# A change to a kernel

A Trainium2 kernel in Tile for eight cores. Each change is traced through the code before it is run; then its result is given, and at the end why.

## The inputs

From the reference program:

~~~python
D_MODEL = 2048
BATCH = 1
SEQ = 256
DEPTH = 1
N_HEADS = 8
HEAD_DIM = 128
V_HEAD_DIM = 2 * HEAD_DIM
QK_WIDTH = N_HEADS * 2 * HEAD_DIM
ATTN_WIDTH = N_HEADS * V_HEAD_DIM
ROPE_THETA = 10000.0
Q_BLOCK = 128
SUBLN_EPS = 1e-5
LAMBDA_STD = 0.1
CONV_CH = D_MODEL
CONV_WIDTH = 31
LN_EPS = 1e-5
D_FF = 4 * D_MODEL
NORM_EPS = 1e-6
NEG_INF = -1e30
IN_WIDTH = 2 * QK_WIDTH + ATTN_WIDTH + 2 * CONV_CH + 2 * D_MODEL
SPLITS = (QK_WIDTH, 2 * QK_WIDTH, 2 * QK_WIDTH + ATTN_WIDTH,
          2 * QK_WIDTH + ATTN_WIDTH + 2 * CONV_CH,
          2 * QK_WIDTH + ATTN_WIDTH + 2 * CONV_CH + D_MODEL)
kernel_name = 'hybrid_diffattn_conformer_gated'
_first_inputs = setup_float32
_narrow_inputs = setup_float32
~~~

The reference program's inputs, by name, type and shape, before any split over the cores:

~~~text
x: bfloat16 [1, 256, 2048]
pre_mix_gain: bfloat16 [1, 2048]
w_in: bfloat16 [1, 2048, 14336]
lambda_q1: bfloat16 [1, 128]
lambda_k1: bfloat16 [1, 128]
lambda_q2: bfloat16 [1, 128]
lambda_k2: bfloat16 [1, 128]
subln_gain: bfloat16 [1, 256]
glu_bias: bfloat16 [1, 4096]
dw_kernel: bfloat16 [1, 31, 2048]
dw_bias: bfloat16 [1, 2048]
conv_ln_gain: bfloat16 [1, 2048]
conv_ln_bias: bfloat16 [1, 2048]
w_conv_out: bfloat16 [1, 2048, 2048]
b_conv_out: bfloat16 [1, 2048]
w_out: bfloat16 [1, 2048, 2048]
post_mix_gain: bfloat16 [1, 2048]
pre_ff_gain: bfloat16 [1, 2048]
w_ff1: bfloat16 [1, 2048, 8192]
w_ff2: bfloat16 [1, 8192, 2048]
post_ff_gain: bfloat16 [1, 2048]
~~~

## The kernel

This version passes the check below. Parts that the changes do not touch are left out, as marked.

~~~python
import contextlib
import numpy as np
import ml_dtypes
import concourse.bass as bass
from concourse import mybir
ALL = ("core_a", "core_b", "hbm")
F32 = mybir.dt.float32
F32R = mybir.dt.float32r
BF = mybir.dt.bfloat16
AF = mybir.ActivationFunctionType
OP = mybir.AluOpType
AX = mybir.AxisListType
GROUPS = [list(range(8))]
def input_shard_spec():
    return {
        "conv_ln_gain": (None, ALL),
        "conv_ln_bias": (None, ALL),
        "b_conv_out": (None, ALL),
        "dw_kernel": (None, None, ALL),
        "dw_bias": (None, ALL),
        "w_conv_out": (None, None, ALL),
        "w_out": (None, None, ALL),
        "w_ff1": (None, None, ALL),
        "w_ff2": (None, ALL, None),
    }
def kernel(tc, ins, outs):
    nc = tc.nc
    V, S, T, G = nc.vector, nc.scalar, nc.tensor, nc.gpsimd
# ... lines 29 to 39 left out
    with contextlib.ExitStack() as st:
        cst = st.enter_context(tc.sbuf_pool(name="cst", bufs=1))
# ... lines 42 to 45 left out
        psB = st.enter_context(tc.psum_pool(name="psB", bufs=4))
        st.enter_context(tc.manual_schedule(engines={mybir.EngineType.PE, mybir.EngineType.SP}))
        SLOT = {"xr": 0, "w_cv": 1, "w_cg": 2, "w_q": 3, "dia0": 4, "dia1": 5, "w_k": 6, "w_v": 7, "w_ga": 8, "w_gc": 9,
# ... lines 49 to 52 left out
        def w8(name, cols=4096):
            return ring.tile([128, cols], BF, name=name, offset=int(SLOT[name] * 8192))
        sent, hold = [], []
        def load(out, in_, depth=None, small=False):
            depth = depth or (6 if len(sent) < 16 else 4)
            i = nc.sync.dma_start(out=out, in_=in_)
            if not small and len(sent) >= depth:
                tc.add_manual_dep(i.ins, sent[-depth].ins.name,
                                  mybir.DependencyInfo(mybir.DependencyClass.Sync, mybir.DependencyReason.DATA),
                                  reason="bounded load queue")
            while hold:
                tc.add_manual_dep(i.ins, hold.pop().ins.name,
# ... lines 65 to 68 left out
        ident = cst.tile([128, 128], BF, name="ident")
        ident = ident[:]
        wtile = cst.tile([128, 128], BF, name="wtile")
        V.memset(wtile[:], 1.0)
        G.affine_select(ident, wtile[:], pattern=[[1, 128]], compare_op=OP.is_equal, fill=0.0, base=0, channel_multiplier=-1)
        vrowA = cst.tile([16, 2, 128], BF, name="vrowA")
# ... lines 75 to 80 left out
        wdw = cst.tile([8, 4, 256], BF, name="wdw")
# ... lines 82 to 84 left out
        def in_piece(nm, t, i, step):
            v = t[:].rearrange("p (c n) -> p c n", c=16)
            load(out=v[:, i * step:(i + 1) * step, :],
                              in_=wsrc[:, i * step:(i + 1) * step, bass.ds(pid * 256 + widx[nm] * 2048, 256)])
            return v
        def load_in(nm, pieces=4):
            t = w8("w_" + nm)
            for i in range(pieces):
                v = in_piece(nm, t, i, 16 // pieces)
            return v
        def load_x(i):
            load(out=xr[:, :, 512 * i:512 * i + 512], in_=xsrc[:, :, 512 * i:512 * i + 512])
# ... lines 97 to 108 left out
        vrowB = cst.tile([32, 128], BF, name="vrowB")
        pidg = G.partition_id()
        def own(nm, row, off=0):
            G.dma_start(out=vrowB[row:row + 2, :], in_=ins[nm][0, bass.ds(pidg * 256 + off, 256)].rearrange("(c p) -> c p", p=128))
# ... lines 113 to 119 left out
        rp = cst.tile([128, 512], F32, name="rp")
# ... lines 121 to 124 left out
        negm = cst.tile([128, 128], BF, name="negm")
# ... lines 126 to 128 left out
        lamr = cst.tile([1, 4, 128], BF, name="lamr")
# ... lines 130 to 136 left out
        w["gc"] = wgc[:].rearrange("p (c n) -> p c n", c=16)
        def load_w(nm, src, cols, pieces=4):
            t = w8(nm)
            n = 4096 // cols
            v = t[:].rearrange("p (c n) -> p c n", n=cols)
            s = max(1, n // pieces)
            cp = 1024 if n < pieces else cols
            for i in range(0, n, s):
                for c0 in range(0, cols, cp):
                    load(out=v[:, i:i + s, c0:c0 + cp], in_=src[:, i:i + s, c0:c0 + cp])
            return v
# ... lines 148 to 154 left out
        blk32 = cst.tile([128, 128], F32, name="blk32")
        permT = cst.tile([128, 135], BF, name="permT")
        xrow = cst.tile([128, 2, 256], BF, name="xrow")
        gpostB = cst.tile([128, 256], BF, name="gpostB")
        gpfB = cst.tile([128, 256], BF, name="gpfB")
        def piece(dst, src):
            return lambda: load(out=dst, in_=src)
        def ff1_piece(i, j):
            def go():
                if j == 0:
                    ff1.append(w8(f"ff1_{i}")[:].rearrange("p (c n) -> p c n", n=1024))
                load(out=ff1[i][:, j:j + 1, :], in_=ff1s[:, 4 * i + j:4 * i + j + 1, :])
            return go
        def ff2_piece(i, c):
            def go():
                if c == 0:
                    ff2.append(w8(f"ff2_{i}")[:].rearrange("p (c n) -> p c n", n=512))
                load(out=ff2[i][:, c:c + 2, :], in_=ff2s[:, c:c + 2, 512 * i:512 * i + 512])
            return go
        def tabs():
            load(out=blk32[:], in_=tab_blk[:], small=True)
            load(out=permT[:], in_=tab_perm[:], small=True)
            for h in range(2):
                load(out=xrow[:, h, :], in_=ins["x"][0, bass.ds(pid * 16 + 128 * h, 16), :].rearrange("r (g c) -> (r g) c", c=256), small=True)
            load(out=gpostB[:], in_=ins["post_mix_gain"][0].rearrange("(o g c) -> o g c", o=1, c=256).broadcast_to([16, 8, 256]), small=True)
            load(out=gpfB[:], in_=ins["post_ff_gain"][0].rearrange("(o g c) -> o g c", o=1, c=256).broadcast_to([16, 8, 256]), small=True)
        todo = [lambda i=i: in_piece("ga", wga, i, 4) for i in range(2, 4)]
        todo += [lambda i=i: in_piece("gc", wgc, i, 4) for i in range(4)]
        todo += [piece(wco[:, i:i + 4, :], wcos[:, i:i + 4, :]) for i in range(0, 16, 4)]
        todo += [piece(wout[:, i:i + 4, :], wouts[:, i:i + 4, :]) for i in range(0, 16, 4)]
        todo += [ff1_piece(i, j) for i in range(4) for j in range(4)]
        todo += [ff2_piece(0, c) for c in range(0, 8, 2)] + [tabs]
        todo += [ff2_piece(i, c) for i in range(1, 4) for c in range(0, 8, 2)]
        def pump(n, gate=None):
            if gate is not None:
                hold.append(gate)
            for _ in range(min(n, len(todo))):
                todo.pop(0)()
        eye32 = cst.tile([128, 128], F32, name="eye32")
        V.tensor_copy(eye32[:], ident)
        eye32 = eye32[:]
        ones32 = cst.tile([128, 128], F32, name="ones32")
        G.memset(ones32[:], 1.0)
        onesr = cst.tile([128, 128], F32R, name="onesr")
        G.tensor_copy(onesr[:], ones32[:])
        onesr = onesr[:]
        eps6 = cst.tile([128, 1], F32, name="eps6")
        G.memset(eps6[:], 1e-6)
        onec = cst.tile([128, 1], BF, name="onec")
        V.memset(onec[:], 1.0 / 2048)
        onec = onec[:]
        half = cst.tile([128, 8], F32, name="nhalf")
        V.memset(half[:], -0.5)
        cpad = cst.tile([128, 2, 287], BF, name="cpad")
        V.memset(cpad[:, :, 0:31], 0.0)
        id4 = cst.tile([128, 32], BF, name="id4")
        with nc.allow_low_precision("sum of one 1 and three 0"):
            V.tensor_reduce(id4[:], ident.rearrange("p (c m) -> p m c", c=4), AX.X, OP.add)
        def rsqrt(out, in_, n):
            return G.tensor_tensor(out, in_, half[:, 0:n], OP.pow)
        def rsqrt_act(out, in_, **kw):
            S.activation(out, in_, AF.Abs_reciprocal_sqrt, **kw)
        def diag(cols):
            dg = wk.tile([128, 2, 128], F32R, name="dg", tag="dg", bufs=2)
            for i, c in enumerate(cols):
                if isinstance(c, tuple):
                    V.tensor_scalar(dg[:, i, :], eye32, c[0], c[1], OP.mult, OP.mult)
                else:
                    last = V.tensor_scalar(dg[:, i, :], eye32, c, None, OP.mult)
                    if len(last_copy) == 2:
                        last_copy.append(last)
            return dg[:, 0:len(cols), :]
        def bcast(dst_ps, dg):
            T.matmul(dst_ps, lhsT=onesr, rhs=dg, start=True, stop=True)
        def warm(n):
            wp = psB.tile([128, 512], F32, name="wp", tag="pb")
            for i in range(n):
                T.matmul(wp[:].rearrange("p (a b) -> p a b", b=128), lhsT=wtile[:], rhs=wtile[:].rearrange("p (o b) -> p o b", o=1).broadcast_to([128, 4, 128]), start=True, stop=True)
        warm(5)
        xss = cst.tile([128, 2, 4], F32, name="xss")
        junk = cst.tile([128, 512], BF, name="junk")
        uT = cst.tile([128, 16, 256], BF, name="uT")
        xg2 = cst.tile([128, 16, 256], BF, name="xg2")
        gA = cst.tile([128, 32], F32, name="gA")
        g_pre, g_ff = gA[:, 0:16], gA[:, 16:32]
        pts = []
        def xpose(q, mid=None):
            n = 2
            pt = psB.tile([128, 4, 256], BF, name="pt", tag="pb")
            for c in range(4):
                if c == 2 and mid:
                    mid()
                for t in range(2):
                    T.transpose(pt[:, c, 128 * t:128 * t + 128], xr[:, t, 512 * q + 128 * c:512 * q + 128 * c + 128], ident)
            for c in range(0, 4, n):
                V.tensor_tensor(uT[:, 4 * q + c:4 * q + c + n, :], pt[:, c:c + n, :],
                                g_pre[:, 4 * q + c:4 * q + c + n].rearrange("p (c o) -> p c o", o=1).broadcast_to([128, n, 256]), OP.mult)
            pts.append(pt)
        last_copy = [None]
        def xcopy(q):
            for c in range(4):
                last_copy[0] = S.activation(xg2[:, 4 * q + c, :], pts[q][:, c, :], AF.Copy, scale=g_ff[:, 4 * q + c:4 * q + c + 1])
        def xsq(q):
            for t in range(2):
                S.activation(junk[:], xr[:, t, 512 * q:512 * q + 512], AF.Square, accum_out=xss[:, t, q:q + 1])
        def u_(c):
            return uT[:, c, :]
        def proj(wv, act, name, lo=0, hi=256, mid=None):
            p = psA.tile([128, 2, 256], F32, name=name, tag="pa")
            for c in range(16):
                if mid and c in mid:
                    mid[c]()
                for t in range(2):
                    T.matmul(p[:, t, lo:hi], lhsT=wv[:, c, 128 * t:128 * t + 128], rhs=act(c),
                             start=(c == 0 and t == 0), stop=(c == 15), skip_group_check=True)
            return p
        def gains(i):
            pgA = psB.tile([128, 16], BF, name="pgA", tag="pb")
            T.transpose(pgA[:], vrowA[:, i, :], ident[0:16, 0:16])
            (S.copy if i else V.tensor_copy)(gA[:, 16 * i:16 * i + 16], pgA[:])
        act_order = contextlib.ExitStack()
        act_order.enter_context(tc.manual_schedule(engines={mybir.EngineType.Activation, mybir.EngineType.DVE}))
        xpose(0, lambda: gains(0))
        xsq(0)
        dw4 = cst.tile([128, 8, 8], BF, name="dw4")
# ... lines 280 to 286 left out
        def taps():
            pd = psA.tile([128, 8, 8], F32, name="pd", tag="pa")
            for b in range(8):
                for q in range(4):
                    T.matmul(pd[32 * q:32 * q + 32, b, :], lhsT=wdw[:, q, 32 * b:32 * b + 32], rhs=ident[0:8, 0:8], start=True, stop=True, skip_group_check=True)
            pds.append(pd)
        def dw4_copy():
            V.tensor_scalar(dw4[:], pds[0][:], 0.5, None, OP.mult)
        def mid8():
            taps()
            xpose(3)
            dw4_copy()
            xsq(3)
            xcopy(1)
            xcopy(2)
            xcopy(3)
            act_order.close()
        def mid4():
            xpose(2)
            xsq(2)
        pcv = proj(w["cv"], u_, "pcv", mid={3: mid4, 8: mid8})
        vT_ = cst.tile([128, 18], F32, name="vT_")
        cc = cst.tile([128, 10], F32, name="ccols")
# ... lines 310 to 312 left out
        rB = cst.tile([128, 256], F32, name="rB")
        cosr, sinr = cosb, sinb
        rstdc = cst.tile([128, 2], F32, name="rstdc")
        def cg4():
            pgB = psB.tile([128, 32], BF, name="pgB", tag="pb")
            T.transpose(pgB[:, 0:18], vrowB[0:18, :], ident[0:18, 0:18])
            V.tensor_copy(vT_[:], pgB[:, 0:18])
            V.tensor_scalar(cc[:, 0:2], vT_[:, 2:4], 0.5, None, OP.mult)
            V.tensor_scalar(cc[:, 2:6], vT_[:, 4:8], 0.5, None, OP.mult)
            V.tensor_scalar(cc[:, 6:8], vT_[:, 12:14], 0.4, None, OP.mult)
            V.tensor_tensor(cc[:, 8:10], vT_[:, 14:16], vT_[:, 16:18], OP.mult)
        def cg12():
            rstd = cst.tile([128, 2, 2], F32, name="rstd")
            G.tensor_tensor(rstd[:], xss[:, :, 0:2], xss[:, :, 2:4], OP.add)
            G.tensor_tensor(rstd[:, :, 0], rstd[:, :, 0], rstd[:, :, 1], OP.add)
            G.tensor_scalar(rstd[:, :, 1], rstd[:, :, 0], 1.0 / 2048, 1e-6, OP.mult, OP.add)
            last_copy.append(rsqrt(rstdc[:], rstd[:, :, 1], 2))
            dgs["u"] = diag([rstdc[:, t:t + 1] for t in range(2)])
        dgs = {}
        def cg14():
            pr = psB.tile([128, 256], F32, name="pr", tag="pb")
            bcast(pr[:].rearrange("p (t s) -> p t s", t=2), dgs["u"])
            V.tensor_copy(rB[:], pr[:])
        pcg = proj(w["cg"], u_, "pcg", mid={0: cg12, 7: cg4, 10: cg14})
        b_val, b_co, dwb = vT_[:, 0:2], vT_[:, 8:10], vT_[:, 10:12]
        hb_gate, hln_g, hln_b, sub4, ggo = cc[:, 0:2], cc[:, 2:4], cc[:, 4:6], cc[:, 6:8], cc[:, 8:10]
        def two(ap, n=256):
            return ap.rearrange("p (o s) -> p o s", o=1).broadcast_to([128, 2, n])
        for b in range(4, 8):
            with tc.issue_after(last_copy[1].ins):
                G.tensor_tensor(W4[:, b], id4[:].rearrange("p (o m) -> p o m", o=1).broadcast_to([128, 8, 32]),
                                dw4[:, b, :].rearrange("p (g o) -> p g o", o=1).broadcast_to([128, 8, 32]), OP.mult)
        zv = wk.tile([128, 2, 256], F32, name="zv", tag="zz")
        zg = wk.tile([128, 2, 256], F32, name="zg", tag="zz")
        zgi = V.tensor_tensor(zg[:], pcg[:], two(rB[:]), OP.mult)
        with tc.issue_after(zgi.ins):
            V.tensor_tensor(zv[:], pcv[:], two(rB[:]), OP.mult)
        for t in range(2):
            V.tensor_scalar(zv[:, t, :], zv[:, t, :], b_val[:, t:t + 1], None, OP.add)
        sg = wk.tile([128, 2, 256], F32, name="sg", tag="sg")
        for t in range(2):
            S.activation(sg[:, t, :], zg[:, t, :], AF.Tanh, scale=0.5, bias=hb_gate[:, t:t + 1])
        for t in range(2):
            cpi = V.scalar_tensor_tensor(cpad[:, t, 31:287], sg[:, t, :], 1.0, zv[:, t, :], OP.add, OP.mult)
        def rope(p, o, name, lo, hi):
            n = hi - lo
            a = wk.tile([128, 2, 256], F32, name=name + "a", tag="zz")
            b = wk.tile([128, 2, 256], F32, name=name + "b", tag="zz2")
            V.tensor_tensor(a[:, :, 0:n], p[:, :, lo:hi], two(cosr[:, lo:hi], n), OP.mult)
            for i, j in [(0, 64), (64, 0)]:
                V.tensor_tensor(b[i:i + 64, :, 0:n], p[j:j + 64, :, lo:hi],
                                sinr[i:i + 64, lo:hi].rearrange("p (o s) -> p o s", o=1).broadcast_to([64, 2, n]), OP.mult)
            V.tensor_tensor(o[:, :, lo:hi], a[:, :, 0:n], b[:, :, 0:n], OP.add)
        spi = []
        def spread():
            x4 = X4.rearrange("p (t c) n -> p t c n", t=2)
            for i in range(16):
                q, c = i % 4, i // 4
                e = "VSGVVVSVGVVSVGVV"[i]
                o, z = x4[32 * q:32 * q + 32, :, c, :], cpad[32 * c:32 * c + 32, :, 28 + q:284 + q]
                if e == "S":
                    S.activation(o, z, AF.Copy)
                elif e == "G":
                    G.tensor_copy(o, z)
                else:
                    spi.append(V.tensor_copy(o, z))
        qT = cst.tile([128, 2, 256], BF, name="qT")
        kT = cst.tile([128, 2, 256], BF, name="kT")
        spread()
        with tc.issue_after(spi[-1].ins):
            V.tensor_tensor(rp[0:64].rearrange("p (i s) -> p i s", i=2), rp[0:64].rearrange("p (i s) -> p i s", i=2),
                            rB[0:64].rearrange("p (o s) -> p o s", o=1).broadcast_to([64, 2, 256]), OP.mult)
            V.tensor_copy(rp[64:128], rp[0:64])
            V.tensor_scalar(rp[0:64, 256:512], rp[0:64, 256:512], -1.0, None, OP.mult)
        pq = proj(w["q"], u_, "pq")
        lam = cst.tile([1, 8], F32, name="lam")
        lj = cst.tile([1, 2, 128], F32, name="lj")
        with tc.issue_after(spi[-1].ins):
            for i in range(2):
                V.tensor_tensor(lj[:, i, :], lamr[:, 2 * i, :], lamr[:, 2 * i + 1, :], OP.mult)
        V.reduce_sum(lam[:, 0:2], lj[:], axis=AX.X)
        S.activation(lam[:, 2:4], lam[:, 0:2], AF.Exp)
        V.tensor_tensor(lam[:, 4:5], lam[:, 3:4], lam[:, 2:3], OP.subtract)
        V.tensor_scalar(lam[:, 4:5], lam[:, 4:5], -0.2, None, OP.add)
        lamc = cst.tile([128, 1], F32, name="lamc")
        neglam = lamc[:]
        def lam_all():
            plam = psB.tile([128, 1], F32, name="plam", tag="pb")
            T.matmul(plam[:], lhsT=ones32[0:1, :], rhs=lam[0:1, 4:5], start=True, stop=True)
            V.tensor_copy(lamc[:], plam[:])
        rope(pq, qT, "q", 0, 256)
        scl = float(128 ** -0.5)
        aT = cst.tile([128, 384], BF, name="aT")
        ma = cst.tile([128, 2, 256], F32, name="ma")
        P = cst.tile([128, 2, 256], F32, name="P")
        gate = {"ga": cst.tile([128, 2, 256], F32, name="gga"), "gc": cst.tile([128, 2, 256], F32, name="ggc")}
        att = {}
        def scores(b):
            nk = 128 * (b + 1)
            ps = psB.tile([128, 2, 256], F32, name="ps", tag="pb")
            for m in range(2):
                T.matmul(ps[:, m, 0:nk], lhsT=qT[:, m, 128 * b:128 * b + 128], rhs=kT[:, m, 0:nk], start=(m == 0), stop=False, skip_group_check=True)
                T.matmul(ps[:, m, nk - 128:nk], lhsT=ident, rhs=negm, start=False, stop=True, skip_group_check=True)
            att["s%d" % b] = ps
        def maxes(b):
            nk = 128 * (b + 1)
            ps = att["s%d" % b]
            mx = wk.tile([128, 2], F32, name="mx", tag="mx")
            V.reduce_max(mx[:], ps[:, :, 0:nk], axis=AX.X)
            V.tensor_scalar(mx[:], mx[:], -scl, None, OP.mult)
            att["s%d" % b] = ps, mx
        def exps(b):
            nk = 128 * (b + 1)
            ps, mx = att["s%d" % b]
            p = wk.tile([128, 2, 256], F32, name="p", tag="p")
            l = wk.tile([128, 2], F32, name="l", tag="l")
            for m in range(2):
                S.activation(p[:, m, 0:nk], ps[:, m, 0:nk], AF.Exp, scale=scl, bias=mx[:, m:m + 1], accum_out=l[:, m:m + 1])
            att["s%d" % b] = p, l
        def softmax(b):
            nk = 128 * (b + 1)
            p, l = att["s%d" % b]
            r = wk.tile([128, 2], F32, name="r", tag="r")
            V.reciprocal(r[:], l[:])
            V.tensor_tensor(r[:, 1:2], r[:, 1:2], neglam, OP.mult)
            att["s%d" % b] = p, r
        def softmax_b(b):
            nk = 128 * (b + 1)
            p, r = att["s%d" % b]
            a = wk.tile([128, 256], BF, name="a", tag="a")
            V.tensor_scalar(p[:, 1, 0:nk], p[:, 1, 0:nk], r[:, 1:2], None, OP.mult)
            V.scalar_tensor_tensor(a[:, 0:nk], p[:, 0, 0:nk], r[:, 0:1], p[:, 1, 0:nk], OP.mult, OP.add)
            att[b] = a
        def atrans(b):
            nk = 128 * (b + 1)
            pat = psB.tile([128, 256], BF, name="pat", tag="pb")
            for kb in range(b + 1):
                T.transpose(pat[:, 128 * kb:128 * kb + 128], att[b][:, 128 * kb:128 * kb + 128], ident)
            S.activation(aT[:, 128 * b:128 * b + nk], pat[:, 0:nk], AF.Copy)
        def aout(b):
            po = psB.tile([128, 256], F32, name="po", tag="pb")
            for kb in range(b + 1):
                T.matmul(po[:], lhsT=aT[:, 128 * b + 128 * kb:128 * b + 128 * kb + 128], rhs=vS[:, kb, :], start=(kb == 0), stop=(kb == b))
            oss = wk.tile([128, 2], F32, name="oss", tag="oss")
            S.activation(junk[:, 0:256], po[:], AF.Square, accum_out=oss[:, 0:1])
            G.tensor_scalar(oss[:, 0:1], oss[:, 0:1], 1.0 / 256, 1e-5, OP.mult, OP.add)
            rsqrt(oss[:, 1:2], oss[:, 0:1], 1)
            att["o%d" % b] = po, oss
        def aout_b(b):
            po, oss = att["o%d" % b]
            on = wk.tile([128, 256], BF, name="on", tag="on")
            S.activation(on[:], po[:], AF.Copy, scale=oss[:, 1:2])
            att["o%d" % b] = on
        def otrans(b):
            pot = psB.tile([128, 2, 128], BF, name="pot", tag="pb")
            on = att["o%d" % b]
            for t in range(2):
                T.transpose(pot[:, t, :], on[:, 128 * t:128 * t + 128], ident)
            lo, hi = 128 * b, 128 * b + 128
            V.tensor_tensor(ma[:, :, lo:hi], gate["ga"][:, :, lo:hi], pot[:], OP.mult)
        st.enter_context(tc.manual_schedule(engines={mybir.EngineType.DVE, mybir.EngineType.Activation}))
        cr = cst.tile([128, 2, 256], BF, name="cr")
        csq = cst.tile([128, 2, 256], BF, name="csq")
        ldg = {}
        def conv():
            for t in range(2):
                pc = psB.tile([128, 256], F32, name="pc", tag="pb")
                for g in range(7, -1, -1):
                    z = 28 - 4 * g
                    for c in range(4):
                        T.matmul(pc[32 * c:32 * c + 32, z:], lhsT=W4[:, 4 * t + c, g, :], rhs=X4[:, 4 * t + c, 0:256 - z],
                                 start=(g == 7), stop=(g == 0), skip_group_check=True)
                S.activation(cr[:, t, :], pc[:], AF.Identity, bias=dwb[:, t:t + 1])
                S.activation(csq[:, t, :], pc[:], AF.Square, bias=dwb[:, t:t + 1])
        lall = xch.tile([128, 8, 4], F32, name="lall")
        def ln_stats():
            pst = psB.tile([128, 4], F32, name="pst", tag="pb")
            for h in range(2):
                for s_, src in enumerate([cr, csq]):
                    for t in range(2):
                        T.matmul(pst[:, 2 * s_ + h:2 * s_ + h + 1], lhsT=src[:, t, 128 * h:128 * h + 128], rhs=onec, start=(t == 0), stop=(t == 1))
            lst = cst.tile([128, 4], F32, name="lst")
            gate_i = S.copy(lst[:], pst[:])
            with tc.collective(replica_groups=GROUPS, shared_outs=[lall[:]], sems=1, stream="ln") as col:
                n = col.remote_dma_broadcast_einops(lall[:], lst[:], remote_sem=col.sems[0], repeat="R p f -> S p R f")
                col.wait_inc(col.sems[0], n, acquire=[lall[:]])
            return gate_i
        lnv = cst.tile([128, 12], F32, name="lnv")
        def ln_var():
            V.tensor_reduce(lnv[:, 0:4], lall[:].rearrange("p r f -> p f r"), AX.X, OP.add)
            V.tensor_tensor(lnv[:, 4:6], lnv[:, 0:2], lnv[:, 0:2], OP.mult)
            V.tensor_tensor(lnv[:, 6:8], lnv[:, 2:4], lnv[:, 4:6], OP.subtract)
            V.tensor_scalar(lnv[:, 8:10], lnv[:, 6:8], 0.0, 1e-5, OP.max, OP.add)
            rsqrt(lnv[:, 10:12], lnv[:, 8:10], 2)
        def ln_diag(h):
            r = lnv[:, 10 + h:11 + h]
            ldg[h] = diag([r, (r, lnv[:, h:h + 1])])
        cs = cst.tile([128, 2, 2, 128], BF, name="cs")
        call = {}
        def ln_bcast(h):
            plr = psB.tile([128, 2, 128], F32, name="plr", tag="pb")
            bcast(plr[:], ldg[h])
            return plr
        def ln_norm(h, plr):
            rs = slice(128 * h, 128 * h + 128)
            cn = wk.tile([128, 2, 128], F32, name="cn", tag="zz")
            V.tensor_tensor(cn[:], cr[:, :, rs], plr[:, 0:1, :].broadcast_to([128, 2, 128]), OP.mult)
            V.tensor_tensor(cn[:], cn[:], plr[:, 1:2, :].broadcast_to([128, 2, 128]), OP.subtract)
            return cn
        def ln_tanh(h, cn):
            cth = wk.tile([128, 2, 128], F32, name="cth", tag="sg")
            for t in range(2):
                S.activation(cth[:, t, :], cn[:, t, :], AF.Tanh, scale=hln_g[:, t:t + 1], bias=hln_b[:, t:t + 1])
            return cth
        lnch = {}
        def ln_ch(h, cn):
            ch = wk.tile([128, 2, 128], F32, name="ch", tag="zz2")
            for t in range(2):
                if h:
                    S.activation(ch[:, t, :], cn[:, t, :], AF.Identity, scale=hln_g[:, t:t + 1], bias=hln_b[:, t:t + 1])
                else:
                    V.tensor_scalar(ch[:, t, :], cn[:, t, :], hln_g[:, t:t + 1], hln_b[:, t:t + 1], OP.mult, OP.add)
            lnch[h] = ch
        def ln_silu(h, cn, cth, mid=None):
            ch = lnch[h]
            if mid:
                mid()
            i = V.scalar_tensor_tensor(cs[:, h], cth[:], 1.0, ch[:], OP.add, OP.mult)
            call[h] = gather("call" + "AB"[h], cs[:, h], "c%d" % h)
            return i
        def gather(nm, src, stream):
            dst = w8(nm, 2048)[:].rearrange("p (r t c) -> p r t c", t=2, r=8)
            with tc.collective(replica_groups=GROUPS, shared_outs=[dst], sems=1, stream=stream) as col:
                n = col.remote_dma_broadcast_einops(dst, src, remote_sem=col.sems[0], repeat="R p t f -> S p R t f")
                col.wait_inc(col.sems[0], n, acquire=[dst])
            return dst
        def gate_evict(nm, p, lo, hi, base=0):
            z = wk.tile([128, 2, 256], F32, name="z" + nm, tag="zz")
            V.tensor_tensor(z[:, :, lo:hi], p[:, :, lo - base:hi - base], two(rB[:, lo:hi], hi - lo), OP.mult)
            S.activation(gate[nm][:, :, lo:hi], z[:, :, lo:hi], AF.Tanh, scale=0.5)
        def u_half(h):
            return lambda c: uT[:, c, 128 * h:128 * h + 128]
        def cat(tl):
            return lambda c: tl[:, c // 2, c % 2, :]
        def ga_evict(h, p):
            gate_evict("ga", p, 128 * h, 128 * h + 128, 128 * h)
        def ga_scale(h):
            lo, hi = 128 * h, 128 * h + 128
            for t in range(2):
                S.activation(gate["ga"][:, t, lo:hi], gate["ga"][:, t, lo:hi], AF.Identity, scale=sub4[:, t:t + 1], bias=sub4[:, t:t + 1])
        def gc_evict(h, p):
            gate_evict("gc", p, 128 * h, 128 * h + 128, 128 * h)
        def gc_scale(h):
            lo, hi = 128 * h, 128 * h + 128
            S.activation(P[:, :, lo:hi], gate["gc"][:, :, lo:hi], AF.Copy, scale=0.5, bias=0.5)
        mT = cst.tile([128, 2, 2, 128], BF, name="mT")
        mall = {}
        def conv_out(h, mid=None):
            lo, hi = 128 * h, 128 * h + 128
            pco = proj(wco, cat(call[h]), "pco", 0, 128, mid=mid)
            mc = wk.tile([128, 2, 128], F32, name="mc", tag="zz2")
            for t in range(2):
                V.scalar_tensor_tensor(mc[:, t, :], pco[:, t, 0:128], b_co[:, t:t + 1], P[:, t, lo:hi], OP.add, OP.mult)
            i = V.tensor_tensor(mT[:, h], mc[:], ma[:, :, lo:hi], OP.add)
            mall[h] = gather("mall" + "AB"[h], mT[:, h], "m%d" % h)
            return i
        yT = cst.tile([128, 2, 2, 128], BF, name="yT")
        yg = cst.tile([128, 2, 2, 128], BF, name="yg")
        ysall, yall, ydg = {}, {}, {}
        ysq_ = {}
        def w_out(h, mid=None, after=None):
            py = proj(wout, cat(mall[h]), "py", 0, 128, mid=mid)
            ysq = wk.tile([128, 2, 128], BF, name="ysq", tag="ysq")
            S.activation(ysq[:], py[:, :, 0:128], AF.Square)
            if after:
                after()
            for t in range(2):
                V.tensor_scalar(yg[:, h, t, :], py[:, t, 0:128], ggo[:, t:t + 1], None, OP.mult)
            S.activation(yT[:, h], py[:, :, 0:128], AF.Copy)
            ysq_[h] = ysq
        def w_stat(h):
            ysq = ysq_[h]
            pys = psB.tile([128, 1], F32, name="pys", tag="pb")
            for t in range(2):
                T.matmul(pys[:], lhsT=ysq[:, t, :], rhs=onec, start=(t == 0), stop=(t == 1))
            yst = wk.tile([128, 1], F32, name="yst", tag="yst")
            i = V.tensor_copy(yst[:], pys[:])
            dst = w8("yall" + "AB"[h], 2048)[:].rearrange("p (r t c) -> p r t c", t=2, r=8)
            ysall[h] = xch.tile([128, 8, 1], F32, name="ysall%d" % h)
            with tc.collective(replica_groups=GROUPS, shared_outs=[dst, ysall[h][:]], sems=2, stream="y%d" % h) as col:
                n2 = col.remote_dma_broadcast_einops(ysall[h][:], yst[:], remote_sem=col.sems[1], repeat="R p f -> S p R f")
                n = col.remote_dma_broadcast_einops(dst, yg[:, h], remote_sem=col.sems[0], repeat="R p t f -> S p R t f")
                col.wait_inc(col.sems[1], n2, acquire=[ysall[h][:]])
                col.wait_inc(col.sems[0], n, acquire=[dst])
            yall[h] = dst
            return i
        def y_sum(h):
            ysum = wk.tile([128, 2], F32, name="ysum", tag="ysum")
            V.tensor_reduce(ysum[:, 0:1], ysall[h][:].rearrange("p r f -> p f r"), AX.X, OP.add)
            if h:
                rsqrt_act(ysum[:, 1:2], ysum[:, 0:1], bias=eps6[:])
            else:
                V.tensor_scalar(ysum[:, 0:1], ysum[:, 0:1], 1e-6, None, OP.add)
                rsqrt(ysum[:, 1:2], ysum[:, 0:1], 1)
            ydg[h] = ysum
        def y_diag(h):
            ydg[h] = diag([ydg[h][:, 1:2]])
        def y_bcast(h):
            pa_ = psB.tile([128, 128], F32, name="pa_", tag="pb")
            bcast(pa_[:].rearrange("p (o s) -> p o s", o=1), ydg[h])
            return pa_
        def ff_in(h, pa_, groups=[(0, 1), (1, 1), (2, 2), (4, 2), (6, 2)]):
            lo, hi = 128 * h, 128 * h + 128
            for r0, n in groups:
                tt = wk.tile([128, 4, 128], BF, name="tt", tag="tt", bufs=2)
                V.tensor_tensor(tt[:, 0:2 * n, :], yall[h][:, r0:r0 + n].rearrange("p r t c -> p (r t) c"),
                                pa_[:].rearrange("p (o s) -> p o s", o=1).broadcast_to([128, 2 * n, 128]), OP.mult)
                xs = xg2[:, 2 * r0:2 * r0 + 2 * n, lo:hi]
                V.tensor_tensor(xs, tt[:, 0:2 * n, :], xs, OP.add)
        fT = cst.tile([128, 8, 256], BF, name="fT")
        def ff1_evict(h, i, pf):
            lo, hi = 128 * h, 128 * h + 128
            for k in range(0, 4, 2):
                rl = wk.tile([128, 2, 128], F32, name="rl", tag="rl", bufs=2)
                S.activation(rl[:], pf[:, k:k + 2, :], AF.Relu)
                V.tensor_tensor(fT[:, 4 * i + k:4 * i + k + 2, lo:hi], rl[:], rl[:], OP.mult)
        pfs = {}
        def ff1_half(h, mid, blocks):
            lo, hi = 128 * h, 128 * h + 128
            pf = [psA.tile([128, 4, 128], F32, name=f"pf{i}", tag="pa") for i in range(2)]
            pfs[h] = pf
            for i, cr_ in blocks:
                for c in cr_:
                    if (i, c) in mid:
                        mid[(i, c)]()
                    for j in (range(8) if i is None else range(4 * i, 4 * i + 4)):
                        T.matmul(pf[j // 4][:, j % 4, :], lhsT=ff1[c // 4][:, c % 4, 128 * j:128 * j + 128], rhs=xg2[:, c, lo:hi],
                                 start=(c == 0 and j % 4 == 0), stop=(c == 15), skip_group_check=True)
                if i is not None:
                    ff1_evict(h, i, pf[i])
        hs = cst.tile([128, 10], F32, name="hs")
        hrow = cst.tile([128, 2, 256], F32, name="hrow")
        rsq = cst.tile([128, 4], F32, name="rsq")
        def squares(src, k):
            for rt in range(2):
                S.activation(junk[:, 0:256], src[:, rt, :], AF.Square, accum_out=rsq[:, k + rt:k + rt + 1])
        def rowsum(k):
            pp = psB.tile([128, 2], F32, name="ppr", tag="pb")
            T.matmul(pp[:], lhsT=blk32[:], rhs=rsq[:, k:k + 2], start=True, stop=True)
            return pp
        def hrow_a():
            pp = rowsum(0)
            rsqrt_act(hs[:, 2:4], pp[:], scale=1.0 / 2048, bias=eps6[:])
            for rt in range(2):
                V.scalar_tensor_tensor(hrow[:, rt, :], yrow[:, rt, :], hs[:, 2 + rt:3 + rt], gpostB[:], OP.mult, OP.mult)
            V.tensor_tensor(hrow[:], hrow[:], xrow[:], OP.add)
        def hrow_b():
            pp = rowsum(2)
            V.tensor_scalar(hs[:, 4:6], pp[:], 1.0 / 2048, 1e-6, OP.mult, OP.add)
            V.scalar_tensor_tensor(hs[:, 8:10], hs[:, 4:6], 1e-6, hs[:, 4:6], OP.mult, OP.mult)
        fin = cst.tile([128, 2, 256], BF, name="fin")
        outv = outs[0][0].rearrange("(t s r) (g c) -> t (r g) s c", t=2, s=8, r=16, c=256)
        frA = cst.tile([128, 256], BF, name="frA")
        def sum_rows(i, src, groups):
            with tc.collective(replica_groups=GROUPS, shared_outs=[frA[:]], shared_ins=[src], sems=1, stream="s%d" % i) as col:
                n = 0
                for k, g in enumerate(groups):
                    n += col.remote_dma_broadcast_einops(frA[g::8], src[:, 256 * k:256 * k + 256], remote_sem=col.sems[0], reduce="R (S p) c -> S p c", op=OP.add)
                col.wait_inc(col.sems[0], n, acquire=[frA[:]])
        def ff2_first(mid={}):
            fp = w8("fp0", 2048)
            pq = {}
            for n4, js in [(0, range(4)), (1, range(4)), (0, range(4, 8)), (1, range(4, 8)), (2, range(8)), (3, range(8))]:
                if js[0] == 0:
                    pq[n4] = psA.tile([128, 512], F32, name="pff2", tag="pa")
                for j in js:
                    if (n4, j) in mid:
                        mid[(n4, j)]()
                    T.matmul(pq[n4][:], lhsT=fT[:, j, 0:128], rhs=ff2[n4][:, j, :], start=(j == 0), stop=(j == 7))
                if js[-1] == 7:
                    S.activation(fp[:, 512 * n4:512 * n4 + 512], pq[n4][:], AF.Copy)
                    if n4:
                        g = 0 if n4 == 1 else 2 * n4
                        sum_rows(n4, fp[:, 256 * g:512 * n4 + 512], range(g, 2 * n4 + 2))
        def ff2_second(mid={}):
            fp = w8("fp1", 2048)
            parts = []
            pq = {}
            for n4, js in [(0, range(4)), (1, range(4)), (0, range(4, 8)), (1, range(4, 8)), (2, range(8))]:
                if js[0] == 0:
                    pq[n4] = psA.tile([128, 512], F32, name="pff2", tag="pa")
                for j in js:
                    if (n4, j) in mid:
                        mid[(n4, j)]()
                    T.matmul(pq[n4][:], lhsT=fT[:, j, 128:256], rhs=ff2[n4][:, j, :], start=(j == 0), stop=(j == 7))
                if js[-1] == 7:
                    S.activation(fp[:, 512 * n4:512 * n4 + 512], pq[n4][:], AF.Copy)
                    if n4 == 1:
                        parts.append(scatter(1, 0, fp[:, 0:1024], 1024))
                    elif n4 == 2:
                        parts.append(scatter(1, 1, fp[:, 1024:1536], 512))
            for i in range(2):
                c0 = 1536 + 256 * i
                pq_ = psA.tile([128, 256], F32, name="pff2", tag="pa")
                for j in range(8):
                    T.matmul(pq_[:], lhsT=fT[:, j, 128:256], rhs=ff2[3][:, j, 256 * i:256 * i + 256], start=(j == 0), stop=(j == 7))
                pend["copy"] = S.activation(fp[:, c0:c0 + 256], pq_[:], AF.Copy)
                parts.append(scatter(1, 2 + i, fp[:, c0:c0 + 256], 256))
            return parts
        def scatter(rt, i, src, n):
            r = w8(f"rc{rt}{i}", n)[:]
            with tc.collective(replica_groups=GROUPS, shared_outs=[r], sems=1, stream="r%d%d" % (rt, i)) as col:
                n = col.remote_dma_broadcast_einops(r, src, remote_sem=col.sems[0], rearrange="R (S p) c -> S (R p) c")
                col.wait_inc(col.sems[0], n, acquire=[r])
            return r
        def reduce(fr, parts, i):
            g0 = [0, 4, 6, 7][i]
            for g in range(g0, [4, 6, 7, 8][i]):
                T.matmul(fr[:], lhsT=permT[:, 7 - g:135 - g], rhs=parts[i][:, 256 * (g - g0):256 * (g - g0) + 256], start=(g == 0), stop=(g == 7))
        pend = {}
        def finish_a(rt, parts):
            fr = frA
            if rt:
                fr = psB.tile([128, 256], F32, name="frp", tag="pb")
                for i in range(4):
                    reduce(fr, parts, i)
            fs = cst.tile([128, 6], F32, name=f"fs{rt}")
            S.activation(junk[:, 0:256], fr[:], AF.Square, accum_out=fs[:, 0:1])
            ft = wk.tile([128, 256], F32, name="ft", tag="ft")
            V.tensor_tensor(ft[:], fr[:], gpfB[:], OP.mult)
            pend[rt] = fs, ft
        stores = []
        def finish_b(rt):
            fs, ft = pend[rt]
            pp = psB.tile([128, 1], F32, name="ppf", tag="pb")
            T.matmul(pp[:], lhsT=blk32[:], rhs=fs[:, 0:1], start=True, stop=True)
            rsqrt_act(fs[:, 3:4], pp[:], scale=1.0 / 2048, bias=hs[:, 8 + rt:9 + rt])
            V.scalar_tensor_tensor(fin[:, rt, :], ft[:], fs[:, 3:4], hrow[:, rt, :], OP.mult, OP.add)
            fall = w8(f"fall{rt}", 2048)[:].rearrange("p (r c) -> p r c", r=8)
            n = 4 if rt else 1
            for i in range(n):
                rows_ = slice(128 // n * i, 128 // n * (i + 1))
                with tc.collective(replica_groups=GROUPS, shared_outs=[fall[rows_]], sems=1, stream="f%d%d" % (rt, i)) as col:
                    m = col.remote_dma_broadcast_einops(fall[rows_], fin[rows_, rt, :], remote_sem=col.sems[0], repeat="R p c -> S p R c")
                    col.wait_inc(col.sems[0], m, acquire=[fall[rows_]])
                stores.append((rt, i, fall, rows_))
        def store(after=None):
            while stores:
                rt, i, fall, rows_ = stores.pop(0)
                o = nc.sync.dma_start(out=outv[rt][rows_], in_=fall[rows_])
                if after is not None:
                    tc.add_manual_dep(o.ins, after.ins.name, mybir.DependencyInfo(mybir.DependencyClass.Sync, mybir.DependencyReason.DATA),
                                      reason="store behind the exchange")
        sv = {}
        vS = cst.tile([128, 2, 256], BF, name="vS")
        def v_half(h, mid):
            pv = psA.tile([128, 256], F32, name="pv", tag="pa")
            for c in range(16):
                if c in mid:
                    mid[c]()
                T.matmul(pv[:], lhsT=uT[:, c, 128 * h:128 * h + 128], rhs=w["v"][:, c, :], start=(c == 0), stop=(c == 15))
            S.activation(vS[:, h, :], pv[:], AF.Copy, scale=rstdc[:, h:h + 1])
        def norm(h):
            sv["cn%d" % h] = ln_norm(h, ln_bcast(h))
        def tanh(h):
            sv["ct%d" % h] = ln_tanh(h, sv["cn%d" % h])
        def silu(h, n):
            ln_ch(h, sv["cn%d" % h])
            pump(n, ln_silu(h, sv["cn%d" % h], sv["ct%d" % h]))
        def attA():
            scores(0)
            maxes(0)
            exps(0)
        def soft(b):
            softmax(b)
            softmax_b(b)
        pk = proj(w["k"], u_, "pk", mid={2: conv, 5: lambda: pump(8, ln_stats())})
        ln_var()
        ln_diag(0)
        rope(pk, kT, "k", 0, 128)
        v_half(0, {3: lambda: (norm(0), tanh(0)), 11: attA, 14: lam_all})
        silu(0, 8)
        soft(0)
        rope(pk, kT, "k", 128, 256)
        sv["ga"] = proj(w["ga"], u_half(0), "pga", 0, 128, mid={})
        def aoutA():
            aout(0)
            ga_evict(0, sv["ga"])
            ga_scale(0)
        def att1():
            scores(1)
            maxes(1)
            ln_diag(1)
        pgc_ = proj(w["gc"], u_half(0), "pgc", 0, 128, mid={1: lambda: atrans(0), 5: aoutA, 11: att1})
        aout_b(0)
        exps(1)
        gc_evict(0, pgc_)
        gc_scale(0)
        def otr0():
            otrans(0)
            soft(1)
        pump(3, conv_out(0, {6: otr0}))
        v_half(1, {4: lambda: atrans(1), 8: lambda: norm(1)})
        tanh(1)
        def wA():
            aout(1)
            w_out(0)
        sv["ga"] = proj(w["ga"], u_half(1), "pga", 0, 128, mid={1: lambda: silu(1, 1), 8: wA, 12: lambda: pump(5, w_stat(0))})
        aout_b(1)
        ga_evict(1, sv["ga"])
        ga_scale(1)
        pgc_ = proj(w["gc"], u_half(1), "pgc", 0, 128, mid={8: lambda: y_sum(0), 9: lambda: otrans(1)})
        y_diag(0)
        gc_evict(1, pgc_)
        gc_scale(1)
        sq_ = wk.tile([128, 1], F32, name="sq_", tag="sq_")
        S.activation(sq_[:], gate["gc"][:, 1, 255:256], AF.Abs_reciprocal_sqrt, scale=0.0, bias=eps6[:])
        def first():
            sv["pa"] = y_bcast(0)
            ff_in(0, sv["pa"], [(0, 1), (1, 1), (2, 1)])
        pump(5, conv_out(1, {4: first}))
        ff_in(0, sv["pa"], [(3, 1), (4, 2), (6, 2)])
        def sum1():
            y_sum(1)
            y_diag(1)
        ff1_half(0, {(None, 7): lambda: w_out(1), (None, 9): lambda: pump(99, w_stat(1)), (None, 12): sum1, (None, 14): lambda: sv.update(pb=y_bcast(1))}, [(None, range(16))])
        ff_in(1, sv["pb"], [(0, 1), (1, 1), (2, 2)])
        for i in range(2):
            ff1_evict(0, i, pfs[0][i])
        ff_in(1, sv["pb"], [(4, 2), (6, 2)])
        yr = cst.tile([128, 2, 256], BF, name="yr")
        yrow = xch.tile([128, 2, 256], BF, name="yrow")
        def rows():
            for rt in range(2):
                pyr = psB.tile([128, 256], BF, name="pyr", tag="pb")
                for t in range(2):
                    T.transpose(pyr[:, 128 * t:128 * t + 128], yT[:, rt, t, :], ident)
                S.activation(yr[:, rt, :], pyr[:], AF.Copy)
            with tc.collective(replica_groups=GROUPS, shared_outs=[yrow[:]], sems=1, stream="yr") as col:
                n = col.remote_dma_broadcast_einops(yrow[:], yr[:], remote_sem=col.sems[0], rearrange="R (S p) t c -> S (p R) t c")
                col.wait_inc(col.sems[0], n, acquire=[yrow[:]])
        ff1_half(1, {(None, 2): rows, (1, 8): lambda: squares(yrow, 0)}, [(None, range(8)), (0, range(8, 16)), (1, range(8, 16))])
        ff2_first({(0, 2): hrow_a, (0, 6): lambda: squares(hrow, 2), (3, 0): hrow_b})
        frB = ff2_second({(0, 5): lambda: finish_a(0, None), (2, 1): lambda: finish_b(0)})
        finish_a(1, frB)
        store(pend["copy"])
        finish_b(1)
        store()
~~~

## The check

Each version is built for the chip and then run in the instruction-level simulator with its race detector on. The run must end, and the outputs must be finite and agree with the reference within bounds. A version can fail by a data race, a semaphore race, a deadlock, NaN or inf, wrong values, a read of memory that it has not written, or a refusal by the build. The simulator fills memory that was never written with NaN and refuses most reads of bytes that still belong to an earlier tile. Tile gives a tile its slot at its first write; tiles of one tag take their slots in the order in which the code first writes them, while other ready work may be reordered; a deadlock over slots is found when the kernel is built.

## Change 1, to the kernel above

~~~diff
--- before.py
+++ after.py
@@ -646,19 +646,24 @@
                     if (i, c) in mid:
                         mid[(i, c)]()
                     for j in (range(8) if i is None else range(4 * i, 4 * i + 4)):
+                        if j == 4 and (i, c + 0.5) in mid:
+                            mid[(i, c + 0.5)]()
                         T.matmul(pf[j // 4][:, j % 4, :], lhsT=ff1[c // 4][:, c % 4, 128 * j:128 * j + 128], rhs=xg2[:, c, lo:hi],
                                  start=(c == 0 and j % 4 == 0), stop=(c == 15), skip_group_check=True)
                 if i is not None:
                     ff1_evict(h, i, pf[i])
         hs = cst.tile([128, 10], F32, name="hs")
         hrow = cst.tile([128, 2, 256], F32, name="hrow")
-        rsq = cst.tile([128, 4], F32, name="rsq")
+        rsq = cst.tile([128, 4], F32R, name="rsq")
+        blkr = cst.tile([128, 128], F32R, name="blkr")
+        G.tensor_copy(blkr[:], blk32[:])
         def squares(src, k):
             for rt in range(2):
-                S.activation(junk[:, 0:256], src[:, rt, :], AF.Square, accum_out=rsq[:, k + rt:k + rt + 1])
+                with nc.allow_low_precision("sums of squares, rounded to float32r for the matmul"):
+                    S.activation(junk[:, 0:256], src[:, rt, :], AF.Square, accum_out=rsq[:, k + rt:k + rt + 1])
         def rowsum(k):
             pp = psB.tile([128, 2], F32, name="ppr", tag="pb")
-            T.matmul(pp[:], lhsT=blk32[:], rhs=rsq[:, k:k + 2], start=True, stop=True)
+            T.matmul(pp[:], lhsT=blkr[:], rhs=rsq[:, k:k + 2], start=True, stop=True)
             return pp
         def hrow_a():
             pp = rowsum(0)
@@ -736,18 +741,21 @@
                 fr = psB.tile([128, 256], F32, name="frp", tag="pb")
                 for i in range(4):
                     reduce(fr, parts, i)
-            fs = cst.tile([128, 6], F32, name=f"fs{rt}")
-            S.activation(junk[:, 0:256], fr[:], AF.Square, accum_out=fs[:, 0:1])
+            fs = cst.tile([128, 2], F32, name=f"fs{rt}")
+            fq = cst.tile([128, 2], F32R, name=f"fq{rt}")
+            with nc.allow_low_precision("sums of squares, rounded to float32r for the matmul"):
+                S.activation(junk[:, 0:256], fr[:], AF.Square, accum_out=fq[:, 0:1])
+            V.tensor_copy(fq[:, 1:2], onec)
             ft = wk.tile([128, 256], F32, name="ft", tag="ft")
             V.tensor_tensor(ft[:], fr[:], gpfB[:], OP.mult)
-            pend[rt] = fs, ft
+            pend[rt] = fs, ft, fq
         stores = []
         def finish_b(rt):
-            fs, ft = pend[rt]
-            pp = psB.tile([128, 1], F32, name="ppf", tag="pb")
-            T.matmul(pp[:], lhsT=blk32[:], rhs=fs[:, 0:1], start=True, stop=True)
-            rsqrt_act(fs[:, 3:4], pp[:], scale=1.0 / 2048, bias=hs[:, 8 + rt:9 + rt])
-            V.scalar_tensor_tensor(fin[:, rt, :], ft[:], fs[:, 3:4], hrow[:, rt, :], OP.mult, OP.add)
+            fs, ft, fq = pend[rt]
+            pp = psB.tile([128, 2], F32, name="ppf", tag="pb")
+            T.matmul(pp[:], lhsT=blkr[:], rhs=fq[:], start=True, stop=True)
+            rsqrt_act(fs[:, 0:1], pp[:, 0:1], scale=1.0 / 2048, bias=hs[:, 8 + rt:9 + rt])
+            V.scalar_tensor_tensor(fin[:, rt, :], ft[:], fs[:, 0:1], hrow[:, rt, :], OP.mult, OP.add)
             fall = w8(f"fall{rt}", 2048)[:].rearrange("p (r c) -> p r c", r=8)
             n = 4 if rt else 1
             for i in range(n):
@@ -790,7 +798,7 @@
         ln_var()
         ln_diag(0)
         rope(pk, kT, "k", 0, 128)
-        v_half(0, {3: lambda: (norm(0), tanh(0)), 11: attA, 14: lam_all})
+        v_half(0, {5: lambda: (norm(0), tanh(0)), 13: attA, 15: lam_all})
         silu(0, 8)
         soft(0)
         rope(pk, kT, "k", 128, 256)
@@ -814,10 +822,7 @@
         pump(3, conv_out(0, {6: otr0}))
         v_half(1, {4: lambda: atrans(1), 8: lambda: norm(1)})
         tanh(1)
-        def wA():
-            aout(1)
-            w_out(0)
-        sv["ga"] = proj(w["ga"], u_half(1), "pga", 0, 128, mid={1: lambda: silu(1, 1), 8: wA, 12: lambda: pump(5, w_stat(0))})
+        sv["ga"] = proj(w["ga"], u_half(1), "pga", 0, 128, mid={1: lambda: silu(1, 1), 8: lambda: aout(1), 10: lambda: w_out(0), 13: lambda: pump(5, w_stat(0))})
         aout_b(1)
         ga_evict(1, sv["ga"])
         ga_scale(1)
@@ -835,7 +840,7 @@
         def sum1():
             y_sum(1)
             y_diag(1)
-        ff1_half(0, {(None, 7): lambda: w_out(1), (None, 9): lambda: pump(99, w_stat(1)), (None, 12): sum1, (None, 14): lambda: sv.update(pb=y_bcast(1))}, [(None, range(16))])
+        ff1_half(0, {(None, 7.5): lambda: w_out(1), (None, 9): lambda: pump(99, w_stat(1)), (None, 12): sum1, (None, 14): lambda: sv.update(pb=y_bcast(1))}, [(None, range(16))])
         ff_in(1, sv["pb"], [(0, 1), (1, 1), (2, 2)])
         for i in range(2):
             ff1_evict(0, i, pfs[0][i])
~~~

### Trace

1. Inventory, in diff order.
- `ff1_half`: a new hook at `j == 4` with key `(i, c + 0.5)`.
- `rsq`: [128, 4] goes from F32 to F32R.
- New `cst` tile `blkr` [128, 128] F32R, and a Pool copy `G.tensor_copy(blkr[:], blk32[:])` in the definitions section.
- `squares`: its accumulator output is now F32R, inside `allow_low_precision`.
- `rowsum`: `lhsT` goes from `blk32` to `blkr`.
- `finish_a`: `fs` shrinks to 2 columns; new `fq` [128, 2] F32R, column 0 from the accumulator, column 1 from `onec`.
- `finish_b`: `ppf` gets two columns, with `blkr` and `fq` as operands.
- `v_half(0, ...)`: hooks 3, 11, 14 become 5, 13, 15.
- `proj(w["ga"], u_half(1), ...)`: `wA` is split into 8 and 10; `w_stat(0)` moves from 12 to 13.
- `ff1_half(0, ...)`: `w_out(1)` moves from 7 to 7.5.

2. The half-step hook. Does key 7.5 fire exactly once? In the first call `i` is None, so `j` runs 0 to 7. At c=7, j=4, `(None, 7 + 0.5)` is in `mid`, and `w_out(1)` runs after four of that trip's eight matmuls. At c=0 and c=15 no such key exists. In `ff1_half(1)`, the `None` block and block 1 reach j=4, but that call's `mid` has no half key; block 0 has j 0..3 and never reaches j=4. Both `pf` tiles were first written at c=0 (j=0 and j=4), so `py` still takes the next `pa` slot after them, as it did at key 7. `w_stat(1)` at 9 still follows. Closed by `if j == 4 and (i, c + 0.5) in mid`.

3. F32R operands of `rowsum`. `blkr` and `rsq[:, k:k + 2]` are both F32R, with two moving columns and an F32 `pp` [128, 2]. `squares(yrow, 0)` writes columns 0 and 1, and `squares(hrow, 2)` writes 2 and 3, each before its `rowsum`. The accumulator writes sit under `nc.allow_low_precision`. The `rsq` side is sound.

4. Who writes `blkr`, and from what? The only writer is `G.tensor_copy(blkr[:], blk32[:])`. It is not inside a function: it stands at the indentation of `hs = cst.tile(...)`, so it is traced when that line is passed, before `pk = proj(w["k"], ...)`. Is `blk32` written by then? Its only printed writer is `load(out=blk32[:], in_=tab_blk[:], small=True)`, inside `tabs()`. That function is not called where it is defined; it is put into `todo` by `+ [tabs]`.

5. Position of `tabs` in `todo`. Ahead of it are 2 pieces of `ga`, 4 of `gc`, 4 of `wco`, 4 of `wout`, 16 of `ff1` and 4 of `ff2_0`: 2+4+4+4+16+4 = 34. `tabs` is therefore the 35th entry. Only `pump` pops the list. The printed pumps come in this order:
- `pump(8, ln_stats())` during `pk`: 8 popped.
- `silu(0, 8)`: 16.
- `pump(3, conv_out(0, ...))`: 19.
- `silu(1, 1)`: 20.
- `pump(5, w_stat(0))`: 25.
- `pump(5, conv_out(1, ...))`: 30.
- `pump(99, w_stat(1))`: the remaining 17 of 47, `tabs` among them.

The load of `blk32` is thus traced at c=9 of `ff1_half(0)`, far behind the Pool copy. Every printed pump comes after the copy, so at the copy the printed pops number zero. Small parts around `dw4` and `cc` are left out; nothing printed suggests 35 pops there.

6. Could the scheduler put the copy behind the load anyway? Dependencies come from the access history as the instructions are traced. When the copy is traced, `blk32` has no earlier write, so no read-after-write edge exists. The later DMA can only receive a write-after-read edge, which makes it wait for the copy. Pool is not in the visible manual-schedule lists, but freedom to reorder does not reverse that edge. The `lambda`s and deferred calls around it do not help either, since the copy itself is not deferred.

7. What does the copy meet? A tile gets its slot at its first write, and `blk32` has none yet at this read. The bytes that the copy names have not been written as `blk32` on any schedule. If they are read, they are the NaN fill or another tile's bytes. The old code read `blk32` directly in `rowsum`, called from `hrow_a` in `ff2_first`, after the 99-pump; that placement was what made the read legal. This is a fault by tracing order, independent of timing.

8. Downstream, if the read were let through: `blkr` would never be refreshed after the real table landed. `hrow_a`, `hrow_b` and both `finish_b` calls would multiply by that stale copy, and NaN would follow into `hs`, `fin` and the outputs. That is a consequence of the same fault, later than the read.

9. `fq` and `fs`. Column 0 of `fq` is written by the ScalarE accumulator; column 1 by `V.tensor_copy(fq[:, 1:2], onec)`, where `onec` is [128, 1] BF holding 1/2048. Both are written before `rhs=fq[:]`. `fs[:, 0:1]` is first written by `rsqrt_act` and then read as a scalar; only column 0 is used. `ppf` column 1 is a dummy. `fq` itself has no unwritten byte.

10. `v_half(0)` hooks. `norm(0), tanh(0)` at 5, `attA` at 13 and `lam_all` at 15 all lie in c 0..15. The psB first writes keep the order `plr`, `ps`, `plam`. `neglam` is still written before `soft(0)`, which follows `silu(0, 8)`. `kT[:, :, 0:128]` comes from `rope(pk, kT, "k", 0, 128)` above the call. Closed.

11. The split of `wA`. `aout(1)` at 8 takes `po`, `w_out(0)` at 10 takes `py`, and `w_stat(0)` at 13 takes `pys`: the same tag order as before. `ysq_[0]` is set at 10 before its use at 13. `aT` for b=1 came from `atrans(1)` in the preceding `v_half(1)`. `aout_b(1)` follows. Closed.

12. Weighing. The one certain fault is the Pool read of `blk32` before its first write; the other moves close. The forecast is a refusal as a read of never-written memory. NaN in the outputs is the second possibility, should the read itself be tolerated, and a complaint by the builder about a tile without a slot is the third.

Verdict before the run: it reads memory that it has not written, or goes out of bounds (chance of passing: 4 in 100).

### Result

The version read memory that it had not written, or went out of bounds.

~~~text
concourse.bass_interp.WorkerFailure: Worker process crashed during simulation: 1 (exit code 1), 2 (exit code 1), 3 (exit code 1), 4 (exit code 1), 5 (exit code 1), 6 (exit code 1), 7 (exit code 1), 8 (exit code 1)
Worker 1 raised RuntimeError: Attempt to read data for sbuf tensor blk32_187 (id: 24) accessed memory that's uninitialized
(The other workers' errors are in this exception's `raised`, and on stderr.)
~~~

## Trying a fix

Steps 4 to 7 found it: the read of uninitialized `blk32_187` is `G.tensor_copy(blkr[:], blk32[:])`. The repair must trace that copy after the load and before `rowsum(0)`; inside `tabs()`, directly behind the load, it follows the 35th entry wherever that is popped.

~~~diff
--- before.py
+++ after.py
@@ -174,4 +174,5 @@
         def tabs():
             load(out=blk32[:], in_=tab_blk[:], small=True)
+            G.tensor_copy(blkr[:], blk32[:])
             load(out=permT[:], in_=tab_perm[:], small=True)
             for h in range(2):
@@ -657,5 +658,4 @@
         rsq = cst.tile([128, 4], F32R, name="rsq")
         blkr = cst.tile([128, 128], F32R, name="blkr")
-        G.tensor_copy(blkr[:], blk32[:])
         def squares(src, k):
             for rt in range(2):
~~~

The copy now has a read-after-write edge on the load, and `rowsum` and `finish_b` are traced later still. `blkr` is bound before `pump(99, w_stat(1))` calls `tabs`, so the closure resolves. No tile or byte is added. The Pool queue may wait for the load there, which depends only on earlier work. The float32r accumulator outputs and two-column matmuls have not yet been exercised to the end; they are the main remaining risk. Chance of passing: 88 in 100.

The patched version passed the check.

The run confirms that `blkr`, filled behind the load in `tabs()`, serves `rowsum` and `finish_b` within the bounds; the patched version was not run on a chip. The patch cures the fault and keeps every part of the change. It ties the Pool copy to the trace point of the load; `rows`, called later in `ff1_half(1)`, was another place for it. The regrouped hooks and the float32r sums were tested only together.

## Why change 1 failed

The rule, from Tile's tracking in program order: a read depends only on writes traced before it, and a load traced later can only be made to wait behind that read. In the starting kernel `rowsum` and `finish_b` read `blk32` directly, and all those reads are traced after the 99-pump.

A chip would be harmed too (not run): nothing would hold the copy until the table has landed, so `blkr` could keep whatever bytes lay there, and the row sums through it could not be relied on.

The trace in hindsight. Steps 4 to 7 decided it, and they hold: the copy is not deferred, its source is written only by a deferred load, and no dependency can put the copy behind that load. The run settles the doubt left in step 12: the build went through and the simulator refused the read. Step 5 leaned on unprinted parts not popping 35 entries before the copy, and the message bears that out. The patched version passed with the other moves of the change in place, so the check found no second fault behind this one.

To carry over. When a read of a loaded tile, such as a copy or a cast, is added or moved, find the call that actually issues the load, counting a deferred queue's entries against its pumps where there is one, and check that the read is traced after it.
